# A change to a kernel

A Trainium2 kernel in raw Bass. Each change is traced through the code before it is run; then its result is given, and at the end why.

## The inputs

From the reference program:

~~~python
D_MODEL = 1024
BATCH = 1
SEQ = 512
DEPTH = 2
BLOCK_Q = 128
EPS = 1e-6
MLA_HEADS = 6
MLA_Q_LORA = 384
MLA_KV_LORA = 256
MLA_NOPE = 64
MLA_ROPE = 32
MLA_V = 64
ROPE_THETA = 10000.0
DSA_HEADS = 5
DSA_DIM = 64
IDX_HEADS = 8
IDX_DIM = 64
DSA_TOPK = 256
SB_HEADS = 5
SB_DIM = 64
REL_BUCKETS = 32
REL_MAX_DIST = 128
D_FF = -(-8 * D_MODEL // (3 * 256)) * 256
PLE_DIM = 256
MIX_WIDTH = MLA_HEADS * MLA_V + DSA_HEADS * DSA_DIM + SB_HEADS * SB_DIM
IN_SPLITS = (MLA_Q_LORA, MLA_KV_LORA, MLA_ROPE,
             DSA_HEADS * DSA_DIM, DSA_DIM, DSA_DIM,
             IDX_HEADS * IDX_DIM, IDX_DIM, IDX_HEADS,
             SB_HEADS * SB_DIM, SB_HEADS * SB_DIM, SB_HEADS * SB_DIM)
D_IN = sum(IN_SPLITS)
DEPTH_2 = 1
HEAD_DIM = 64
NSA_HEADS = 8
NSA_KV_HEADS = 2
SWA_HEADS = 8
SWA_KV_HEADS = 2
CMP_BLOCK = 32
CMP_STRIDE = 16
CMP_HIDDEN = 256
SLC_BLOCK = 64
N_SELECT = 16
NSA_WINDOW = 512
SWA_WINDOW = 128
Q_BLOCK = 128
RMS_EPS = 1e-6
NEG = -1e30
BIG = 1e30
def setup_inputs(seed=0):
    out = dict(first_inputs(seed))
    for name, value in second_inputs(seed + 1).items():
        if name != "x":
            out[name + "_2"] = value
    return out
def setup_inputs(seed=0):
    import zlib
    import numpy as np
    out = dict(_drawn_inputs(seed))
    spreads = {}
    factors = {'mla_q_norm': 7.504,
     'mla_kv_norm': 4.815,
     'ple_norm': 4.344,
     'b_ada_2': 4.056,
     'g_post_2': 2.675,
     'pe_cmp_k_2': 64.0,
     'pe_cmp_v_2': 8.0}
    for name, (base, spread) in spreads.items():
        noise = np.random.default_rng([zlib.crc32(name.encode()), seed]).standard_normal(out[name].shape)
        drawn = base * np.exp(spread * noise) if base else spread * noise
        out[name] = __import__('jax').numpy.asarray(drawn.astype(out[name].dtype))
    for name, factor in factors.items():
        out[name] = (out[name] * factor).astype(out[name].dtype)
    return out
~~~

## The kernel

This version passes the check below. Parts that the changes do not touch are left out, as marked.

~~~python
import numpy as np
import concourse.bass as bass
from concourse import mybir
F32 = mybir.dt.float32
F32R = mybir.dt.float32r
ALU = mybir.AluOpType
ACT = mybir.ActivationFunctionType
AX_X = mybir.AxisListType.X
P = 128
S = 512
NT = S // P
D = 1024
KD = D // P
# ... lines 14 to 16 left out
Q_LORA, KV_LORA, NOPE, ROPE, VDIM = 384, 256, 64, 32, 64
MLA_H, DSA_H, SB_H, IDX_H = 6, 5, 5, 8
HD = 64
# ... lines 20 to 25 left out
MIX_H = MLA_H + DSA_H + SB_H
BLK = 8
SLOTS = 3
NSA_H = 8
CB, CS, CH = 32, 16, 256
NC = (S - CB) // CS + 1
# ... lines 32 to 38 stand in the diff
    for u in range(n_units + lag):
        if u < n_units:
            order.append(("S", u))
        if u >= lag:
            order.append(("T", u - lag))
            if due is not None:
                order.append(("O", due))
                due = None
            if last_of_head(u - lag):
                due = u - lag
    if due is not None:
        order.append(("O", due))
    return order
def layer_groups():
# ... lines 53 to 65 stand in the diff
        for j in range(FJ):
            g += [("fg", f, j), ("fu", f, j)]
        g += [("fd", f, j) for j in range(KD)]
    g += [("norm", 4)]
# ... lines 70 to 85 left out
NORMS = [(0, KD, D), (KD, 3, Q_LORA), (KD + 3, 2, KV_LORA), (KD + 5, KD, D), (2 * KD + 5, KD, D)]
NORM_TILES = 3 * KD + 5
N_IX = (NT - 1) * IDX_H
MD_UNITS = [u for u in UNITS if HEADS[u[0]][0] != "s"]
# ... lines 90 to 95 stand in the diff
    norm_lo=NORM_TILES,
    iw_out=1, iq_out=4, dqik_out=3, c_out=5, dk_out=2, kr_step=3, kr_copied=2,
    ix_relu=N_IX, ix_acc=N_IX, ix_masked=NT - 1, topk_max=TOPK // 8 * (NT - 1), topk_cut=TOPK // 8 * (NT - 1),
    sel_out=NT - 1, mq_out=MLA_H, mk_out=MLA_H, mv_out=NT, dq_out=2, sqk_out=6, tv_out=NT,
    biased=N_DSA, masked=len(MD_UNITS), exped=len(MD_UNITS), inverted=len(MD_UNITS), scaled=len(MD_UNITS),
# ... lines 101 to 106 left out
def released(key):
# ... lines 108 to 114 left out
    if kind in ("S", "T"):
        u = key[1:]
        head, i = HEADS[n]
        if kind == "T":
# ... lines 119 to 130 stand in the diff
SLOPES = [2.0 ** (-8.0 * (n + 1) / NSA_H) for n in range(NSA_H)]
assert S // 64 <= 16
# ... lines 133 to 197 left out
def tail_blocks():
    up = lambda n: -(-n // BLK) * BLK
    n = 2 + KD * (2 + 4 + 2)
    n = up(n) + KD // 2 * BLK
    n += KD * (4 + 1 + 8) + KD * (2 * KD + 2 * 4) + KD * KD
# ... lines 203 to 211 stand in the diff
          out_t, layers=DEPTH):
    total_chunks = wstream.shape[0]
    layer_chunks = layer_blocks() // BLK
    sem_handles = {}
    def sem(name):
        if name not in sem_handles:
            sem_handles[name] = nc.semaphore(name).__enter__()
        return sem_handles[name]
    base = -(-nc.sbuf_base // 64) * 64
    cursor = [base]
    def sb(name, shape, dt=F32, offset=None):
        words = int(np.prod(shape[1:]))
        at_ = cursor[0] if offset is None else offset
        t = nc.alloc_sbuf_tensor_at(name, shape, dt, offset=at_)
        if offset is None:
            cursor[0] += -(-words * 4 // 32) * 32
        return t
# ... lines 229 to 233 left out
    act_hi = sb("act_hi", [P, KD, S], F32R)
    act_lo = sb("act_lo", [P, KD, S], F32R)
    norm_at = cursor[0]
    sq = sb("sq", [P, 2, S])
    ssum = sb("ssum", [P, S])
# ... lines 239 to 242 left out
    ones = sb("ones", [P, P])
# ... lines 244 to 256 left out
    cursor[0] += 4 * (5 * KD + NT * 3 * NSA_H)
    tail_region = cursor[0]
    bias = sb("bias", [P, DSA_H, S])
    region = cursor[0]
    rel_sb = sb("rel_sb", [REL_BUCKETS, DSA_H], offset=region)
    onehot = sb("onehot", [REL_BUCKETS, 640], offset=region + 64)
# ... lines 263 to 272 stand in the diff
    bq = sb("bq", [P, 3, S])
    bk = sb("bk", [P, 3, S])
    work = cursor[0]
    c_raw = sb("c_raw", [P, 5, S])
    c_hi = sb("c_hi", [P, 5, S], F32R)
    c_lo = sb("c_lo", [P, 5, S], F32R)
    top = cursor[0]
    cursor[0] = work
    xs = sb("xs", [P, 3, S])
# ... lines 282 to 288 stand in the diff
    ff_hi = sb("ff_hi", [P, FJ, S], F32R)
    ff_lo = sb("ff_lo", [P, FJ, S], F32R)
# ... lines 291 to 303 left out
    cursor[0] = tail_region
# ... lines 305 to 332 left out
    cursor[0] = tail_work
# ... lines 334 to 337 left out
    cursor[0] = w1_at
# ... lines 339 to 342 left out
    cursor[0] = qb_at + 8 * KB
# ... lines 344 to 356 left out
        def at(self, name, count):
            return sem(name), self.n * PER.get(name, 0) + count
        def psum(self, *key):
            bank, place, _ = LAYER_GROUPS[key]
            return banks[bank], (sem("psum_ready"), self.n * n_groups + place)
    class Tail(Layer):
# ... lines 363 to 368 stand in the diff
        return (0, t + 1) if SUBS[sub][0] != "swa" else (max(t - 1, 0), min(t, 1) + 1)
    def half(i):
        return slice(64 * (i % 2), 64 * (i % 2) + 64)
    @block.sync
    def _(sp):
        for dst, src in ((g_sb, gains), (eye, c_eye), (rope_q, c_rope_q), (rope_k, c_rope_k),
                         (causal, c_causal), (strict, c_strict)):
            sp.dma_start(dst[:], src).then_inc(sem("consts_in"), 16)
# ... lines 377 to 396 left out
    def _(pool):
        pool.memset(ones[:], 1.0).then_inc(sem("ones_set"), 1)
        pool.memset(eps_col[:], EPS).then_inc(sem("eps_set"), 1)
        def split(s, count, used):
# ... lines 401 to 404 left out
            pool.tensor_scalar(w_hi[s][:], raw[s][:], 1.0, 0.0, ALU.mult, ALU.add).then_inc(sem("split_hi"), 1)
# ... lines 406 to 420 left out
    def _(pe):
        stream = {"block": 0, "pending": 0}
        def finish(ins, last):
            if last:
                ins.then_inc(sem("psum_ready"), 1)
            elif stream["pending"]:
                ins.then_inc(sem("chunk_used"), stream["pending"])
                stream["pending"] = 0
            return ins
# ... lines 430 to 460 left out
        def linear(L, key, tiles, ready=None):
            acc = open_group(L, key)
            n = len(tiles)
            for k, (hi, lo) in enumerate(tiles):
                if ready is not None:
                    pe.wait_ge(*ready(k))
                wh, wl = next_block()
                finish(pe.matmul(acc[:], wh, hi, start=k == 0, stop=False), False)
                finish(pe.matmul(acc[:], wh, lo, start=False, stop=False), False)
                ins = pe.matmul(acc[:], wl, hi, start=False, stop=k == n - 1)
                end_block()
                finish(ins, k == n - 1)
        def tiles_of(hi, lo, n, first=0):
            return [(hi[:, k, :], lo[:, k, :]) for k in range(first, first + n)]
        def token_major(L, kind, hi, lo, n, first=0, per_chunk=2, n_blocks=3):
            accs = [open_group(L, (kind, t)) for t in range(NT)]
            align()
            for k in range(n):
                wh, wl = next_block(n_blocks)
                for t in range(NT):
                    cols = slice(t * P, t * P + P)
                    o = accs[t][:, 0:n_blocks * P]
                    a_hi, a_lo = hi[:, first + k, cols], lo[:, first + k, cols]
                    finish(pe.matmul(o, a_hi, wh, start=k == 0, stop=False), False)
                    finish(pe.matmul(o, a_lo, wh, start=False, stop=False), False)
                    ins = pe.matmul(o, a_hi, wl, start=False, stop=k == n - 1)
# ... lines 487 to 497 stand in the diff
                acc = open_group(L, ("S", i, t))
                cols = slice(t * P, t * P + P)
                if kind == "m":
                    pe.wait_ge(*L.at("mq_out", n + 1))
                    pe.wait_ge(*L.at("mk_out", n + 1))
# ... lines 503 to 514 stand in the diff
                kind, n = HEADS[i]
                acc = open_group(L, ("T", i, t))
                if kind == "s":
# ... lines 518 to 524 stand in the diff
            def output(i):
                kind, n = HEADS[i]
                acc = open_group(L, ("O", i))
                if kind == "s":
                    pe.wait_ge(*L.at("pt_dve", SB_AT[i, NT - 1] + 1))
                else:
                    pe.wait_ge(*L.at("pt_act", MD_AT[i, NT - 1] + 1))
                if kind == "m":
                    pe.wait_ge(*L.at("mv_out", NT))
                else:
                    pe.wait_ge(*L.at("tv_out", NT))
                for k in range(NT):
                    if kind == "m":
                        v = mv[:, k, n * VDIM:(n + 1) * VDIM]
                    elif kind == "d":
                        v = tv[:, k, 0:HD]
                    else:
                        v = tv[:, k, HD * (1 + n):HD * (2 + n)]
                    finish(pe.matmul(acc[half(i), k * P:S], v, pt[:, i % 2, k, k * P:S], start=k == 0,
# ... lines 544 to 549 stand in the diff
                else:
                    output(UNITS[u][0])
# ... lines 552 to 558 left out
        for layer in range(layers):
            L = Layer(layer)
            stream["block"] = layer * layer_chunks * BLK
            hn = tiles_of(act_hi, act_lo, KD)
            norm_sum(L, 0)
            acc = open_group(L, ("iw", 0))
            pe.wait_ge(*L.at("norm_lo", KD))
# ... lines 566 to 576 left out
            for j in range(4):
                linear(L, ("iq", j), hn)
            linear(L, ("dqik", 0), hn)
            for j in range(3):
                linear(L, ("cq", j), hn)
# ... lines 582 to 589 stand in the diff
                    pe.wait_ge(*L.at("dqik_out", 3))
# ... lines 591 to 609 stand in the diff
            norm_sum(L, 3)
            for f in range(FG):
                for j in range(FJ):
                    ready = (lambda k: L.at("norm_lo", NORMS[3][0] + k + 1)) if f == j == 0 else None
                    linear(L, ("fg", f, j), hn, ready)
                    linear(L, ("fu", f, j), hn)
# ... lines 616 to 628 left out
        L = Tail(layers)
        stream["block"] = layers * layer_chunks * BLK
        acc = open_group(L, ("mod", 0))
# ... lines 632 to 639 left out
        acc = open_group(L, ("gw", 0))
# ... lines 641 to 651 left out
        hn = tiles_of(act_hi, act_lo, KD)
# ... lines 653 to 672 left out
        acc = open_group(L, ("kcT", 0))
# ... lines 674 to 676 left out
        acc = open_group(L, ("vcT", 0))
# ... lines 678 to 695 left out
        def t_scores(i, t):
            b, j, e = SUBS[i]
            acc = open_group(L, ("S", i, t))
            first, n = keys_of(i, t)
# ... lines 700 to 704 left out
            if b == "swa":
                head = j + 4 * e
# ... lines 707 to 715 left out
        def t_output(i):
# ... lines 717 to 719 left out
            if b == "sel" and e == 0:
                pe.wait_ge(sem("vc_out"), 4)
                pe.wait_ge(sem("c_pt"), NT)
                rows = half(j)
# ... lines 724 to 726 left out
            if b == "swa":
                for t in range(NT):
                    first, n = keys_of(i, t)
# ... lines 730 to 756 left out
        acc = open_group(L, ("norm", 2))
# ... lines 758 to 760 left out
    def _(act):
        def use_exp_ln():
            act.preload_act_table_set("natural_log_exp_and_others")
        def squares(L, i, src, ready):
            first, n, _ = NORMS[i]
            for k in range(n):
# ... lines 767 to 773 stand in the diff
            ps, ready = L.psum("norm", i)
            act.wait_ge(*ready)
            if i or L.n:
                act.wait_ge(*L.at("norm_x", first))
            act.activation(rstd[:], ps[:], ACT.Ln, bias=eps_col[:], scale=1.0 / dim).then_inc(sem("norm_ln"), 1)
            act.wait_ge(*L.at("norm_ln", i + 1))
            act.activation(rstd[:], rstd[:], ACT.Exp, scale=-0.5).then_inc(sem("norm_rstd"), 1)
            for k in range(n):
                act.wait_ge(*L.at("norm_x", first + k + 1))
                act.activation(hi[:, first_tile + k, :], xn[:, (first + k) % 2, :], ACT.Copy)\
                    .then_inc(sem("norm_hi"), 1)
        def take(L, key, name, pairs, scale=1.0):
            ps, ready = L.psum(*key)
            act.wait_ge(*ready)
            for dst, rows in pairs:
                act.activation(dst, ps[rows, :], ACT.Copy, scale=scale).then_inc(sem(name), 1)
        full, lower, upper = slice(0, P), slice(0, 64), slice(64, P)
# ... lines 791 to 799 left out
        for layer in range(layers):
            L = Layer(layer)
            use_exp_ln()
            if layer == 0:
                squares(L, 0, lambda k: h[:, k, :], lambda k: (sem("x_in"), 16))
# ... lines 805 to 809 left out
            act.activation(iw_w[:].rearrange("p t h -> p (t h)"), ps[:, 0:NT * IDX_H], ACT.Copy,
                           scale=IDX_H ** -0.5).then_inc(sem("iw_out"), 1)
# ... lines 812 to 815 left out
            act.activation(dq[lower, 2, :], ps[lower, :], ACT.Copy, scale=-HD ** -0.5).then_inc(sem("dqik_out"), 1)
            act.activation(ik[lower, :], ps[upper, :], ACT.Copy).then_inc(sem("dqik_out"), 1)
            act.activation(ik[upper, :], ps[upper, :], ACT.Copy).then_inc(sem("dqik_out"), 1)
            for j in range(3):
                take(L, ("cq", j), "c_out", [(c_raw[:, j, :], full)])
            for j in range(2):
                take(L, ("ckv", j), "c_out", [(c_raw[:, 3 + j, :], full)])
            ps, ready = L.psum("x", 0)
# ... lines 824 to 874 stand in the diff
                    act.wait_ge(*L.at("inverted", n - 3))
                act.activation(pr[:, u % 3, 0:width(t)], xs[:, u % 3, 0:width(t)], ACT.Exp,
                               bias=stat_min[:, n % 4:n % 4 + 1], scale=-1.0,
                               accum_out=stat_sum[:, n % 4:n % 4 + 1]).then_inc(sem("exped"), 1)
            def stick_logs(i, t):
# ... lines 880 to 888 left out
                act.activation(b, b, ACT.Exp, scale=-1.0).then_inc(sem("sb_exp"), 1)
                act.wait_ge(*L.at("sb_exp", n + 1))
# ... lines 891 to 897 stand in the diff
                    .then_inc(sem("sb_w"), 1)
            def probs_out(i, t):
                ps, ready = L.psum("T", i, t)
                act.wait_ge(*ready)
                if t == 0 and i >= 2:
                    act.wait_ge(*L.psum("O", i - 2)[1])
                act.activation(pt[:, i % 2, 0:t + 1, t * P:t * P + P],
                               ps[:, 0:width(t)].rearrange("p (k q) -> p k q", q=P), ACT.Copy)\
                    .then_inc(sem("pt_act"), 1)
            def head_out(i):
                ps, ready = L.psum("O", i)
                act.wait_ge(*ready)
                act.activation(act_hi[half(i), i // 2, :], ps[half(i), :], ACT.Copy).then_inc(sem("o_hi"), 1)
            for kind, u in attention_order(len(UNITS), lambda u: UNITS[u][1] == NT - 1):
# ... lines 912 to 917 stand in the diff
                        pi, ptt = UNITS[u - 1]
                        if HEADS[pi][0] == "s":
# ... lines 920 to 933 left out
            act.activation(pp_hi[:], p_raw[:], ACT.Copy).then_inc(sem("p_hi"), 1)
# ... lines 935 to 937 left out
            for f in range(FG):
                for j in range(FJ):
# ... lines 940 to 946 left out
                    act.activation(ff_hi[:, j, :], ffx[:, n % 2, :], ACT.Copy).then_inc(sem("ff_hi"), 1)
# ... lines 948 to 961 left out
        L = Tail(layers)
        use_exp_ln()
        def t_squares(i, src, ready):
            for k in range(KD):
# ... lines 966 to 968 left out
                act.activation(sq[:, k % 2, :], src(k), ACT.Square).then_inc(sem("t_sq"), 1)
        def t_rstd(i):
            ps, ready = L.psum("norm", i)
            act.wait_ge(*ready)
            act.activation(rstd[:], ps[:], ACT.Ln, bias=eps_col[:], scale=1.0 / D).then_inc(sem("t_ln"), 1)
            act.wait_ge(sem("t_ln"), i + 1)
            act.activation(rstd[:], rstd[:], ACT.Exp, scale=-0.5).then_inc(sem("t_rstd"), 1)
# ... lines 976 to 991 left out
        ps, ready = L.psum("gw", 0)
# ... lines 993 to 1015 left out
        ps, ready = L.psum("kcT", 0)
# ... lines 1017 to 1020 left out
        ps, ready = L.psum("vcT", 0)
# ... lines 1022 to 1039 left out
        for kind, u in attention_order(len(TUNITS), lambda u: TUNITS[u][1] == NT - 1):
            i, t = TUNITS[u]
            b, j, e = SUBS[i]
            first, n = keys_of(i, t)
            if kind == "S":
# ... lines 1045 to 1050 left out
                act.activation(pr2[:, u % 3, 0:w], xs2[:, u % 3, 0:w], ACT.Exp, bias=stat_min[:, u % 4:u % 4 + 1],
                               scale=-1.0, accum_out=stat_sum[:, u % 4:u % 4 + 1]).then_inc(sem("t_exped"), 1)
            elif kind == "T":
                ps, ready = L.psum("T", i, t)
                act.wait_ge(*ready)
                if t == 0 and i >= 2:
                    act.wait_ge(*L.psum("O", i - 2)[1])
                act.activation(pt2[:, i % 2, first:first + n, t * P:t * P + P],
                               ps[:, 0:n * P].rearrange("p (k q) -> p k q", q=P), ACT.Copy).then_inc(sem("t_pt"), 1)
            elif e == 1 and b != "sel":
                ps, ready = L.psum("O", i)
                act.wait_ge(*ready)
                act.activation((qb if b == "swa" else qa)[:, j, :], ps[:], ACT.Copy).then_inc(sem("heads_out"), 1)
        for j in range(8):
# ... lines 1065 to 1070 left out
            act.activation(u_hi[:, j, :], ux[:, j % 2, :], ACT.Copy).then_inc(sem("u_hi"), 1)
        for j in range(KD):
# ... lines 1073 to 1079 left out
            act.activation(y_hi[:, j, :], yx[:, 2 + j % 2, :], ACT.Copy).then_inc(sem("y_hi"), 1)
        use_exp_ln()
        for j in range(KD):
# ... lines 1083 to 1086 left out
            act.activation(sq[:, j % 2, :], y2[:, j, :], ACT.Square).then_inc(sem("t_sq"), 1)
        t_rstd(2)
    @block.vector
# ... lines 1090 to 1106 stand in the diff
            dve.wait_ge(*L.at("norm_rstd", i + 1))
            def low(k):
                dve.wait_ge(*L.at("norm_hi", first + k + 1))
                dve.tensor_tensor(lo[:, first_tile + k, :], xn[:, (first + k) % 2, :],
                                  hi[:, first_tile + k, :].bitcast(F32), ALU.subtract).then_inc(sem("norm_lo"), 1)
            for k in range(n):
                if first + k >= 2 or L.n:
                    dve.wait_ge(*L.at("norm_lo", first + k - 1))
                dve.scalar_tensor_tensor(xn[:, (first + k) % 2, :], src(k), g_sb[:, g0 + k:g0 + k + 1], rstd[:],
                                         ALU.mult, ALU.mult).then_inc(sem("norm_x"), 1)
                if k:
                    low(k - 1)
            low(n - 1)
# ... lines 1120 to 1138 left out
        for layer in range(layers):
            L = Layer(layer)
            sums(L, 0)
            normed(L, 0, lambda k: h[:, k, :], act_lo, act_hi)
            ps, ready = L.psum("x", 0)
            dve.wait_ge(*ready)
            dve.tensor_tensor(kr[64:96, 0, :], ps[64:96, :], rope_k[64:96, :], ALU.mult).then_inc(sem("kr_step"), 1)
# ... lines 1146 to 1161 stand in the diff
                        dve.tensor_scalar(isc[:, t - 1, 0:w], relu[:, u % 2, 0:w], col, None, ALU.mult)\
                            .then_inc(sem("ix_acc"), 1)
                    else:
# ... lines 1165 to 1178 stand in the diff
                for t in range(1, NT):
                    if r:
                        dve.wait_ge(*L.at("topk_cut", n + t - 1 - (NT - 1) + 1))
                    dve.max(top8[:, t - 1, :], isc[:, t - 1, 0:width(t)]).then_inc(sem("topk_max"), 1)
# ... lines 1183 to 1186 left out
                n += NT - 1
            for t in range(1, NT):
# ... lines 1189 to 1197 stand in the diff
                    free_x(*UNITS[u - 3])
                if n >= 4:
                    dve.wait_ge(*L.at("exped", n - 3))
                x = xs[:, u % 3, 0:w]
                least = stat_min[:, n % 4:n % 4 + 1]
                src = ps[:, 0:w]
# ... lines 1204 to 1210 stand in the diff
                dve.tensor_tensor_reduce(out=x, in0=src, in1=mask, scale=1.0, scalar=3e38, op0=ALU.add, op1=ALU.min,
                                         accum_out=least).then_inc(sem("masked"), 1)
            def free_x(i, t):
                if HEADS[i][0] == "s":
                    dve.wait_ge(*L.at("sb_w", SB_AT[i, t] + 1))
# ... lines 1216 to 1222 stand in the diff
                inv = stat_inv[:, n % 4:n % 4 + 1]
                dve.reciprocal(inv, stat_sum[:, n % 4:n % 4 + 1]).then_inc(sem("inverted"), 1)
                dve.wait_ge(*L.at("inverted", n + 1))
# ... lines 1226 to 1232 stand in the diff
                x, b = xs[:, u % 3, 0:w], z1[:, n % 2, 0:w]
                dve.wait_ge(*L.at("sb_ln", n + 1))
                dve.scalar_tensor_tensor(x, ps[:, 0:w], 0.0, b, ALU.max, ALU.add).then_inc(sem("sb_neg"), 1)
# ... lines 1236 to 1239 left out
                dve.tensor_tensor(x, ps[:, 0:w], b, ALU.subtract).then_inc(sem("sb_log"), 1)
# ... lines 1241 to 1243 left out
            def probs_out(i, t):
                ps, ready = L.psum("T", i, t)
                dve.wait_ge(*ready)
                if t == 0 and i >= 2:
                    dve.wait_ge(*L.psum("O", i - 2)[1])
                dve.tensor_copy(pt[:, i % 2, 0:t + 1, t * P:t * P + P],
                                ps[:, 0:width(t)].rearrange("p (k q) -> p k q", q=P)).then_inc(sem("pt_dve"), 1)
            if layer == 0:
                dve.wait_ge(sem("bias_in"), 16 * DSA_H)
            for kind, u in attention_order(len(UNITS), lambda u: UNITS[u][1] == NT - 1):
# ... lines 1254 to 1259 stand in the diff
                    if u and HEADS[UNITS[u - 1][0]][0] != "s" and not stick:
                        softmax_scale(*UNITS[u - 1])
                    if u == len(UNITS) - 1 and not stick:
                        softmax_scale(i, t)
                elif kind == "T":
                    if stick:
                        probs_out(i, t)
                else:
                    dve.wait_ge(*L.at("o_hi", i + 1))
                    dve.tensor_tensor(act_lo[half(i), i // 2, :], L.psum("O", i)[0][half(i), :],
                                      act_hi[half(i), i // 2, :].bitcast(F32), ALU.subtract).then_inc(sem("o_lo"), 1)
            def add_to_h(key, name, j):
                ps, ready = L.psum(*key)
                dve.wait_ge(*ready)
                dve.tensor_tensor(h[:, j, :], h[:, j, :], ps[:], ALU.add).then_inc(sem(name), 1)
            def sum_of(i, k):
                first, n, _ = NORMS[i]
                b = sq[:, (first + k) % 2, :]
                dve.wait_ge(*L.at("norm_sq", first + k + 1))
                if k:
                    dve.wait_ge(*L.at("norm_sum", first + k))
                    dve.tensor_tensor(ssum[:], ssum[:], b, ALU.add).then_inc(sem("norm_sum"), 1)
                else:
                    dve.tensor_copy(ssum[:], b).then_inc(sem("norm_sum"), 1)
# ... lines 1284 to 1290 left out
            dve.tensor_tensor(pp_lo[:], p_raw[:], pp_hi[:].bitcast(F32), ALU.subtract).then_inc(sem("p_lo"), 1)
# ... lines 1292 to 1314 left out
            for j in range(KD):
# ... lines 1316 to 1321 left out
                dve.tensor_tensor(h[:, j, :], h[:, j, :], ffx[:, j % 2, :], ALU.add).then_inc(sem("h_ple"), 1)
        L = Tail(layers)
        def t_sums(i):
            for k in range(KD):
                dve.wait_ge(sem("t_sq"), i * KD + k + 1)
                if k:
                    dve.wait_ge(sem("t_sum"), i * KD + k)
                    dve.tensor_tensor(ssum[:], ssum[:], sq[:, k % 2, :], ALU.add).then_inc(sem("t_sum"), 1)
                else:
                    if i:
                        dve.wait_ge(*L.psum("norm", i - 1)[1])
                    dve.tensor_copy(ssum[:], sq[:, 0, :]).then_inc(sem("t_sum"), 1)
        ps, ready = L.psum("mod", 0)
# ... lines 1335 to 1368 left out
        for n, name in enumerate(("kc", "vc")):
            ps, ready = L.psum(name, 0)
            dve.wait_ge(*ready)
            for g in range(2):
                for e in range(2):
                    src = ps[half(g), :]
                    src = bass.AP(src.tensor, src.offset + e, [src.ap[0], [2, CB // 2], [CS, NC]])
# ... lines 1376 to 1403 left out
        def t_mask(i, t):
# ... lines 1405 to 1413 left out
            head = j + 4 * e
# ... lines 1415 to 1454 left out
        for j in range(KD):
# ... lines 1456 to 1463 left out
            dve.tensor_tensor(yx[:, 2 + j % 2, :], yx[:, 0, :], yx[:, 1, :], ALU.add).then_inc(sem("y_out"), 1)
# ... lines 1465 to 1469 left out
        for k in range(KD):
# ... lines 1471 to 1475 left out
            dve.tensor_tensor(h[:, k, :], h[:, k, :], xn[:, k % 2, :], ALU.add).then_inc(sem("x_final"), 1)
# ... lines 1477 to 1502 left out
def layer_stream(w_in, w_uq, w_ukv, w_o, w_gate, w_up, w_down, w_pg, w_pp):
    cuts = np.cumsum([0, Q_LORA, KV_LORA, ROPE, DSA_H * HD, HD, HD, IDX_H * HD, HD, IDX_H,
                      SB_H * HD, SB_H * HD, SB_H * HD])
    cq, ckv, kr, dq, dk, dv, iq, ik, iw, sq, sk, sv = [w_in[:, a:b] for a, b in zip(cuts[:-1], cuts[1:])]
    swap = np.r_[ROPE // 2:ROPE, 0:ROPE // 2]
    out = [pad_cols(np.concatenate(blocks(iw), 1))]
    def tile(w):
        out.extend(blocks(w))
    def tiles(w):
        for j in range(w.shape[1] // P):
            tile(w[:, j * P:(j + 1) * P])
    def rows(w, per_chunk=2):
        padded(out)
        for k, b in enumerate(blocks(w)):
            out.extend(b[:, j * P:(j + 1) * P] for j in range(w.shape[1] // P))
            if k % per_chunk == per_chunk - 1:
                padded(out)
        padded(out)
    tiles(iq)
    tile(np.concatenate([dq[:, 4 * HD:], ik], 1))
# ... lines 1523 to 1540 stand in the diff
        for j in range(f * FJ, (f + 1) * FJ):
# ... lines 1542 to 1550 left out
def tail_stream(w_in, w_o_nsa, w_o_swa, w_out):
# ... lines 1552 to 1558 left out
    def tiles(w):
        for j in range(w.shape[1] // P):
            out.extend(blocks(w[:, j * P:(j + 1) * P]))
# ... lines 1562 to 1638 left out
~~~

## The check

Each version is built for the chip and then run in the instruction-level simulator with its race detector on. The run must end, and the outputs must be finite and agree with the reference within bounds. A version can fail by a data race, a semaphore race, a deadlock, NaN or inf, wrong values, a read of memory that it has not written, or a refusal by the build. The simulator fills memory that was never written with NaN and refuses most reads of bytes that still belong to an earlier tile.

## Change 1, to the kernel above

~~~diff
--- before.py
+++ after.py
@@ -32,7 +32,10 @@
 NCP = 32
 HEADS = [("m", 0), ("s", 0), ("m", 1), ("s", 1), ("m", 2), ("s", 2), ("m", 3), ("s", 3),
          ("m", 4), ("s", 4), ("m", 5), ("d", 0), ("d", 1), ("d", 2), ("d", 3), ("d", 4)]
-UNITS = [(i, t) for i in range(MIX_H) for t in range(NT)]
+UNITS = [(i + e, t) for i in range(0, MIX_H, 2) for t in range(NT) for e in range(2)]
+UNIT_AT = {u: n for n, u in enumerate(UNITS)}
+FILL = {1: ("uq", 1), 3: ("sq", 1), 6: ("sk", 1), 9: ("uq", 2), 12: ("uk", 1), 17: ("s4", 0), 20: ("uq", 3),
+        25: ("uk", 2), 27: ("uq", 4), 29: ("dq", 0), 33: ("uq", 5), 36: ("dq", 1)}
 LAG = 2
 def attention_order(n_units, last_of_head, lag=LAG):
     order, due = [], None
@@ -53,13 +56,13 @@
     g = [("norm", 0), ("iw", 0)]
     g += [("iq", j) for j in range(4)] + [("dqik", 0)]
     g += [("cq", j) for j in range(3)] + [("ckv", j) for j in range(2)] + [("x", 0)]
-    g += [("norm", 1), ("norm", 2)]
-    g += [("ix", t, h) for t in range(1, NT) for h in range(IDX_H)]
-    g += [("uq", h) for h in range(MLA_H)] + [("uk", j) for j in range(3)] + [("uv", t) for t in range(NT)]
-    g += [("dq", j) for j in range(2)] + [("sq", j) for j in range(2)] + [("sk", j) for j in range(2)] + [("s4", 0)]
-    g += [("tv", t) for t in range(NT)]
-    g += [(k, *UNITS[u]) if k != "O" else (k, UNITS[u][0])
-          for k, u in attention_order(len(UNITS), lambda u: UNITS[u][1] == NT - 1)]
+    for t in range(1, NT):
+        g += [("ix", t, h) for h in range(IDX_H)] + ([("norm", t)] if t < 3 else [])
+    g += [("tv", t) for t in range(NT)] + [("sq", 0), ("sk", 0), ("uk", 0)] + [("uv", t) for t in range(NT)] + [("uq", 0)]
+    for k, u in attention_order(len(UNITS), lambda u: UNITS[u][1] == NT - 1):
+        if k == "S" and u in FILL:
+            g.append(FILL[u])
+        g.append((k, *UNITS[u]) if k != "O" else (k, UNITS[u][0]))
     g += [("wo", j) for j in range(KD)]
     g += [("norm", 3)]
     for f in range(FG):
@@ -90,6 +93,7 @@
 SB_UNITS = [u for u in UNITS if HEADS[u[0]][0] == "s"]
 MD_AT = {u: n for n, u in enumerate(MD_UNITS)}
 SB_AT = {u: n for n, u in enumerate(SB_UNITS)}
+D_AT = {u: n for n, u in enumerate(u for u in UNITS if HEADS[u[0]][0] == "d")}
 N_DSA = DSA_H * NT
 PER = dict(
     norm_sq=NORM_TILES, norm_sum=NORM_TILES, norm_ln=5, norm_rstd=5, norm_x=NORM_TILES, norm_hi=NORM_TILES,
@@ -119,12 +123,12 @@
             return [("pt_dve", SB_AT[u] + 1) if head == "s" else ("pt_act", MD_AT[u] + 1)]
         if head == "s":
             return [("sb_log", SB_AT[u] + 1)]
-        return [("masked", MD_AT[u] + 1) if head == "m" else ("biased", i * NT + u[1] + 1)]
+        return [("masked", MD_AT[u] + 1) if head == "m" else ("biased", D_AT[u] + 1)]
     return [{
         "iw": ("iw_out", 1), "iq": ("iq_out", n + 1), "dqik": ("dqik_out", 3), "cq": ("c_out", n + 1),
         "ckv": ("c_out", n + 4), "ix": ("ix_relu", (n - 1) * IDX_H + key[-1] + 1),
         "uq": ("mq_out", n + 1), "uk": ("mk_out", 2 * n + 2), "uv": ("mv_out", n + 1), "dq": ("dq_out", n + 1),
-        "sq": ("sqk_out", n + 1), "sk": ("sqk_out", n + 3), "s4": ("sqk_out", 6), "tv": ("tv_out", n + 1),
+        "sq": ("sqk_out", 2 * n + 1), "sk": ("sqk_out", 2 * n + 2), "s4": ("sqk_out", 6), "tv": ("tv_out", n + 1),
         "wo": ("h_wo", n + 1), "fg": ("silu_out", n * FJ + key[-1] + 1), "fu": ("ff_out", n * FJ + key[-1] + 1),
         "fd": ("h_ffn", n * KD + key[-1] + 1), "pp": ("ple_out", n + 1), "pg": ("sig_out", n + 1),
     }[kind]]
@@ -203,9 +207,9 @@
     return -(-up(n) // (BLK * SLOTS)) * BLK * SLOTS
 def layer_blocks():
     up = lambda n: -(-n // BLK) * BLK
-    n = 1 + 4 * KD + KD + 5 * KD + KD
-    n = up(n + 3 * MLA_H + 2 * 3) + BLK
-    n += 7 * KD + KD // 2 * BLK
+    n = up(1 + 4 * KD + KD + 5 * KD + KD) + KD // 2 * BLK
+    n = up(n + 2 * KD + 2) + BLK
+    n += 3 * MLA_H + 2 * 2 + 5 * KD
     return up(n + KD * KD + FG * (2 * FJ * KD + KD * FJ) + KD * (2 + KD))
 def build(nc, x_t, p_t, wstream, gains, rel_bias, c_rope_q, c_rope_k, c_onehot, c_eye, c_causal, c_strict,
           w_ada, w_cmp1, w_cmp2, pe_t, sinks, c_alibi, c_window, c_cmp, c_seen,
@@ -263,10 +267,14 @@
     rows_sb = sb("rows_sb", [DSA_H, 640], offset=region + 64 + 4 * 640)
     mq = sb("mq", [P, MLA_H, S])
     mk = sb("mk", [P, MLA_H, S])
+    relu = sb("relu", [P, 2, S], offset=cursor[0])
     mv = sb("mv", [P, NT, MLA_H * VDIM])
     dq = sb("dq", [P, 3, S])
     dk = sb("dk", [P, S])
+    tv_at = cursor[0]
     tv = sb("tv", [P, NT, HD * (1 + SB_H)])
+    sq_c = sb("sq_c", [P, 2, S], offset=tv_at)
+    ssum_c = sb("ssum_c", [P, S], offset=tv_at + 2 * 4 * S)
     share = cursor[0]
     iq = sb("iq", [P, 4, S], offset=share)
     ik = sb("ik", [P, S], offset=share + 4 * 4 * S)
@@ -282,7 +290,6 @@
     z1 = sb("z1", [P, 2, S])
     pr = sb("pr", [P, 3, S])
     pt = sb("pt", [P, 2, NT, S])
-    relu = z1
     kr = sb("kr", [P, 2, S], offset=work + 5 * 4 * S * 3)
     top = max(top, cursor[0], work + 5 * 4 * S * 3 + 2 * 4 * S)
     cursor[0] = region
@@ -363,6 +370,8 @@
         def psum(self, *key):
             bank, place, _ = TAIL_GROUPS[key]
             return banks[bank], (sem("psum_ready"), self.n * n_groups + place)
+    def norm_space(i):
+        return (sq_c, ssum_c) if i in (1, 2) else (sq, ssum)
     def width(t):
         return (t + 1) * P
     def keys_of(sub, t):
@@ -487,11 +496,18 @@
                     finish(ins, k == n - 1)
                 if k % per_chunk == per_chunk - 1 or k == n - 1:
                     align()
+        def one_linear(L, name, j):
+            if name == "uq":
+                linear(L, (name, j), tiles_of(c_hi, c_lo, 3), lambda k: L.at("norm_lo", KD + k + 1))
+            elif name == "uk":
+                linear(L, (name, j), tiles_of(c_hi, c_lo, 2, 3), lambda k: L.at("norm_lo", KD + 3 + k + 1))
+            else:
+                linear(L, (name, j), tiles_of(act_hi, act_lo, KD))
         def norm_sum(L, i):
             first, n, _ = NORMS[i]
             acc = open_group(L, ("norm", i))
             pe.wait_ge(*L.at("norm_sum", first + n))
-            finish(pe.matmul(acc[:], ones[:], ssum[:], start=True, stop=True), True)
+            finish(pe.matmul(acc[:], ones[:], norm_space(i)[1][:], start=True, stop=True), True)
         def attention(L):
             def scores(i, t):
                 kind, n = HEADS[i]
@@ -503,12 +519,13 @@
                     pe.wait_ge(*L.at("kr_copied", 2))
                     q, k = mq[:, n, cols], mk[:, n, 0:width(t)]
                 elif kind == "d":
-                    pe.wait_ge(*L.at("dq_out", 2))
+                    if n < 4:
+                        pe.wait_ge(*L.at("dq_out", n // 2 + 1))
                     pe.wait_ge(*L.at("dqik_out", 3))
                     pe.wait_ge(*L.at("dk_out", 2))
                     q, k = dq[half(n), n // 2, cols], dk[half(n), 0:width(t)]
                 else:
-                    pe.wait_ge(*L.at("sqk_out", 6))
+                    pe.wait_ge(*L.at("sqk_out", 2 * (n // 2) + 2))
                     q, k = bq[half(n), n // 2, cols], bk[half(n), n // 2, 0:width(t)]
                 finish(pe.matmul(acc[:, 0:width(t)], q, k, start=True, stop=True), True)
             def transpose(i, t):
@@ -518,7 +535,7 @@
                     pe.wait_ge(*L.at("sb_w", SB_AT[i, t] + 1))
                 else:
                     pe.wait_ge(*L.at("scaled", MD_AT[i, t] + 1))
-                src = pr[:, (i * NT + t) % 3, :]
+                src = pr[:, UNIT_AT[i, t] % 3, :]
                 for k in range(t + 1):
                     cols = slice(k * P, k * P + P)
                     finish(pe.transpose(acc[:, cols], src[:, cols], eye[:]), k == t)
@@ -544,6 +561,8 @@
                                      stop=k == NT - 1), k == NT - 1)
             for kind, u in attention_order(len(UNITS), lambda u: UNITS[u][1] == NT - 1):
                 if kind == "S":
+                    if u in FILL:
+                        one_linear(L, *FILL[u])
                     scores(*UNITS[u])
                 elif kind == "T":
                     transpose(*UNITS[u])
@@ -582,8 +601,6 @@
             for j in range(2):
                 linear(L, ("ckv", j), hn)
             linear(L, ("x", 0), hn)
-            norm_sum(L, 1)
-            norm_sum(L, 2)
             for t in range(1, NT):
                 for n in range(IDX_H):
                     acc = open_group(L, ("ix", t, n))
@@ -591,19 +608,14 @@
                     pe.wait_ge(*L.at("iq_out", 4))
                     finish(pe.matmul(acc[:, 0:width(t)], iq[half(n), n // 2, t * P:t * P + P],
                                      ik[half(n), 0:width(t)], start=True, stop=True), True)
-            for n in range(MLA_H):
-                linear(L, ("uq", n), tiles_of(c_hi, c_lo, 3), lambda k: L.at("norm_lo", KD + k + 1))
-            for j in range(3):
-                linear(L, ("uk", j), tiles_of(c_hi, c_lo, 2, 3), lambda k: L.at("norm_lo", KD + 3 + k + 1))
+                if t < 3:
+                    norm_sum(L, t)
+            token_major(L, "tv", act_hi, act_lo, KD)
+            one_linear(L, "sq", 0)
+            one_linear(L, "sk", 0)
+            one_linear(L, "uk", 0)
             token_major(L, "uv", c_hi, c_lo, 2, 3)
-            for j in range(2):
-                linear(L, ("dq", j), hn)
-            for j in range(2):
-                linear(L, ("sq", j), hn)
-            for j in range(2):
-                linear(L, ("sk", j), hn)
-            linear(L, ("s4", 0), hn)
-            token_major(L, "tv", act_hi, act_lo, KD)
+            one_linear(L, "uq", 0)
             attention(L)
             for j in range(KD):
                 linear(L, ("wo", j), hn, lambda k: L.at("o_lo", 2 * k + 2))
@@ -767,7 +779,7 @@
                 act.wait_ge(*ready(k))
                 if first + k >= 2 or L.n:
                     act.wait_ge(*L.at("norm_sum", first + k - 1))
-                act.activation(sq[:, (first + k) % 2, :], src(k), ACT.Square)\
+                act.activation(norm_space(i)[0][:, (first + k) % 2, :], src(k), ACT.Square)\
                     .then_inc(sem("norm_sq"), 1)
         def norm_rest(L, i, hi, first_tile=0):
             first, n, dim = NORMS[i]
@@ -824,51 +836,58 @@
             act.wait_ge(*ready)
             act.activation(dk[lower, :], ps[lower, :], ACT.Copy).then_inc(sem("dk_out"), 1)
             act.activation(dk[upper, :], ps[lower, :], ACT.Copy).then_inc(sem("dk_out"), 1)
-            squares(L, 1, lambda k: c_raw[:, k, :], lambda k: L.at("c_out", k + 1))
-            norm_rest(L, 1, c_hi, 0)
-            squares(L, 2, lambda k: c_raw[:, 3 + k, :], lambda k: L.at("c_out", 4 + k))
-            norm_rest(L, 2, c_hi, 3)
-            act.wait_ge(*L.at("kr_step", 3))
-            for r in (64, 96):
-                act.activation(mk[r:r + 32, :, :], kr[64:96, 0, :].unsqueeze(1).broadcast_to([32, MLA_H, S]),
-                               ACT.Copy).then_inc(sem("kr_copied"), 1)
-            u = 0
-            for t in range(1, NT):
+            def index_relu(t):
                 for n in range(IDX_H):
+                    u = (t - 1) * IDX_H + n
                     ps, ready = L.psum("ix", t, n)
                     act.wait_ge(*ready)
                     if u >= 2:
                         act.wait_ge(*L.at("ix_acc", u - 1))
                     act.activation(relu[:, u % 2, 0:width(t)], ps[:, 0:width(t)], ACT.Relu)\
                         .then_inc(sem("ix_relu"), 1)
-                    u += 1
-            for j in range(3):
-                take(L, ("uk", j), "mk_out", [(mk[lower, 2 * j, :], lower), (mk[lower, 2 * j + 1, :], upper)])
+            def projection_out(name, j):
+                if name == "uk":
+                    take(L, ("uk", j), "mk_out", [(mk[lower, 2 * j, :], lower), (mk[lower, 2 * j + 1, :], upper)])
+                elif name == "dq":
+                    take(L, ("dq", j), "dq_out", [(dq[:, j, :], full)], -HD ** -0.5)
+                elif name == "sq":
+                    take(L, ("sq", j), "sqk_out", [(bq[:, j, :], full)], HD ** -0.5)
+                elif name == "sk":
+                    take(L, ("sk", j), "sqk_out", [(bk[:, j, :], full)])
+                elif name == "s4":
+                    take(L, ("s4", 0), "sqk_out", [(bq[lower, 2, :], lower)], HD ** -0.5)
+                    take(L, ("s4", 0), "sqk_out", [(bk[lower, 2, :], upper)])
+            squares(L, 1, lambda k: c_raw[:, k, :], lambda k: L.at("c_out", k + 1))
+            index_relu(1)
+            norm_rest(L, 1, c_hi, 0)
+            squares(L, 2, lambda k: c_raw[:, 3 + k, :], lambda k: L.at("c_out", 4 + k))
+            index_relu(2)
+            norm_rest(L, 2, c_hi, 3)
+            act.wait_ge(*L.at("kr_step", 3))
+            for r in (64, 96):
+                act.activation(mk[r:r + 32, :, :], kr[64:96, 0, :].unsqueeze(1).broadcast_to([32, MLA_H, S]),
+                               ACT.Copy).then_inc(sem("kr_copied"), 1)
+            index_relu(3)
+            act.wait_ge(*L.at("norm_sum", KD + 5))
+            for t in range(NT):
+                ps, ready = L.psum("tv", t)
+                act.wait_ge(*ready)
+                act.activation(tv[:, t, :], ps[:, 0:HD * (1 + SB_H)], ACT.Copy).then_inc(sem("tv_out"), 1)
+            projection_out("sq", 0)
+            projection_out("sk", 0)
+            projection_out("uk", 0)
+            act.wait_ge(*L.at("ix_acc", N_IX))
             for t in range(NT):
                 ps, ready = L.psum("uv", t)
                 act.wait_ge(*ready)
                 act.activation(mv[:, t, :], ps[:, 0:MLA_H * VDIM], ACT.Copy).then_inc(sem("mv_out"), 1)
-            for j in range(2):
-                take(L, ("dq", j), "dq_out", [(dq[:, j, :], full)], -HD ** -0.5)
-            for j in range(2):
-                take(L, ("sq", j), "sqk_out", [(bq[:, j, :], full)], HD ** -0.5)
-            for j in range(2):
-                take(L, ("sk", j), "sqk_out", [(bk[:, j, :], full)])
-            ps, ready = L.psum("s4", 0)
-            act.wait_ge(*ready)
-            act.activation(bq[lower, 2, :], ps[lower, :], ACT.Copy, scale=HD ** -0.5).then_inc(sem("sqk_out"), 1)
-            act.activation(bk[lower, 2, :], ps[upper, :], ACT.Copy).then_inc(sem("sqk_out"), 1)
-            for t in range(NT):
-                ps, ready = L.psum("tv", t)
-                act.wait_ge(*ready)
-                act.activation(tv[:, t, :], ps[:, 0:HD * (1 + SB_H)], ACT.Copy).then_inc(sem("tv_out"), 1)
             def before_scores_out(i, t):
-                u = i * NT + t
+                u = UNIT_AT[i, t]
                 if u >= 3:
                     act.wait_ge(*L.psum("T", *UNITS[u - 3])[1])
             def softmax_exp(i, t):
                 n = MD_AT[i, t]
-                u = i * NT + t
+                u = UNIT_AT[i, t]
                 before_scores_out(i, t)
                 act.wait_ge(*L.at("masked", n + 1))
                 if n >= 4:
@@ -891,7 +910,7 @@
                 act.activation(b, b, ACT.Ln, bias=1.0).then_inc(sem("sb_ln"), 1)
             def stick_exp(i, t):
                 n = SB_AT[i, t]
-                u = i * NT + t
+                u = UNIT_AT[i, t]
                 before_scores_out(i, t)
                 act.wait_ge(*L.at("sb_masked", n + 1))
                 act.activation(pr[:, u % 3, 0:width(t)], xs[:, u % 3, 0:width(t)], ACT.Exp)\
@@ -912,6 +931,8 @@
                 i, t = UNITS[u]
                 stick = HEADS[i][0] == "s"
                 if kind == "S":
+                    if u in FILL:
+                        projection_out(*FILL[u])
                     if stick:
                         stick_logs(i, t)
                     if u >= 1:
@@ -1090,17 +1111,18 @@
     def _(dve):
         def sums(L, i):
             first, n, _ = NORMS[i]
+            squares, total = norm_space(i)
             for k in range(n):
-                b = sq[:, (first + k) % 2, :]
+                b = squares[:, (first + k) % 2, :]
                 dve.wait_ge(*L.at("norm_sq", first + k + 1))
                 if k:
                     dve.wait_ge(*L.at("norm_sum", first + k))
-                    dve.tensor_tensor(ssum[:], ssum[:], b, ALU.add).then_inc(sem("norm_sum"), 1)
+                    dve.tensor_tensor(total[:], total[:], b, ALU.add).then_inc(sem("norm_sum"), 1)
                 else:
                     if i or L.n:
                         Lp, ip = (L, i - 1) if i else (Layer(L.n - 1), 4)
                         dve.wait_ge(*Lp.psum("norm", ip)[1])
-                    dve.tensor_copy(ssum[:], b).then_inc(sem("norm_sum"), 1)
+                    dve.tensor_copy(total[:], b).then_inc(sem("norm_sum"), 1)
         def normed(L, i, src, lo, hi, first_tile=0):
             first, n, _ = NORMS[i]
             g0 = L.n * GAIN_PER_LAYER + first
@@ -1146,16 +1168,10 @@
             dve.tensor_tensor(kr[64:96, 1, :], ps[96:128, :], rope_k[96:128, :], ALU.mult).then_inc(sem("kr_step"), 1)
             dve.wait_ge(*L.at("kr_step", 2))
             dve.tensor_tensor(kr[64:96, 0, :], kr[64:96, 0, :], kr[64:96, 1, :], ALU.add).then_inc(sem("kr_step"), 1)
-            sums(L, 1)
-            normed(L, 1, lambda k: c_raw[:, k, :], c_lo, c_hi, 0)
-            sums(L, 2)
-            normed(L, 2, lambda k: c_raw[:, 3 + k, :], c_lo, c_hi, 3)
-            dve.wait_ge(*L.at("norm_lo", KD + 5))
-            dve.wait_ge(*L.at("iw_out", 1))
-            u = 0
-            for t in range(1, NT):
+            def index_sum(t):
                 w = width(t)
                 for n in range(IDX_H):
+                    u = (t - 1) * IDX_H + n
                     dve.wait_ge(*L.at("ix_relu", u + 1))
                     col = iw_w[:, t, n:n + 1]
                     if n == 0:
@@ -1165,14 +1181,21 @@
                         dve.wait_ge(*L.at("ix_acc", u))
                         dve.scalar_tensor_tensor(isc[:, t - 1, 0:w], relu[:, u % 2, 0:w], col, isc[:, t - 1, 0:w],
                                                  ALU.mult, ALU.add).then_inc(sem("ix_acc"), 1)
-                    u += 1
-                dve.wait_ge(*L.at("ix_acc", u))
+                dve.wait_ge(*L.at("ix_acc", t * IDX_H))
                 dve.tensor_tensor(isc[:, t - 1, w - P:w], isc[:, t - 1, w - P:w], causal[:, S - P:S], ALU.subtract)\
                     .then_inc(sem("ix_masked"), 1)
-            for n in range(MLA_H):
+            def rotated_query(n):
                 ps, ready = L.psum("uq", n)
                 dve.wait_ge(*ready)
                 dve.tensor_tensor(mq[:, n, :], ps[:], rope_q[:], ALU.mult).then_inc(sem("mq_out"), 1)
+            sums(L, 1)
+            dve.wait_ge(*L.at("iw_out", 1))
+            index_sum(1)
+            normed(L, 1, lambda k: c_raw[:, k, :], c_lo, c_hi, 0)
+            sums(L, 2)
+            index_sum(2)
+            normed(L, 2, lambda k: c_raw[:, 3 + k, :], c_lo, c_hi, 3)
+            index_sum(3)
             n = 0
             dve.wait_ge(*L.at("ix_masked", NT - 1))
             for r in range(TOPK // 8):
@@ -1189,9 +1212,10 @@
                 dve.wait_ge(*L.at("topk_cut", n - (NT - 1) + t))
                 dve.tensor_scalar(isc[:, t - 1, 0:width(t)], isc[:, t - 1, 0:width(t)], -2e38, BIG,
                                   ALU.is_gt, ALU.mult).then_inc(sem("sel_out"), 1)
+            rotated_query(0)
             def softmax_mask(i, t):
                 kind, m = HEADS[i]
-                n, u, w = MD_AT[i, t], i * NT + t, width(t)
+                n, u, w = MD_AT[i, t], UNIT_AT[i, t], width(t)
                 ps, ready = L.psum("S", i, t)
                 dve.wait_ge(*ready)
                 if u >= 3:
@@ -1204,7 +1228,7 @@
                 mask = causal[:, S - w:S]
                 if kind == "d":
                     dve.tensor_tensor(x, src, bias[:, m, 0:w][:, ::-1], ALU.add).then_inc(sem("biased"), 1)
-                    dve.wait_ge(*L.at("biased", m * NT + t + 1))
+                    dve.wait_ge(*L.at("biased", D_AT[i, t] + 1))
                     src = x
                     if t:
                         mask = isc[:, t - 1, 0:w]
@@ -1216,7 +1240,7 @@
                 else:
                     dve.wait_ge(*L.at("exped", MD_AT[i, t] + 1))
             def softmax_scale(i, t):
-                n, u, w = MD_AT[i, t], i * NT + t, width(t)
+                n, u, w = MD_AT[i, t], UNIT_AT[i, t], width(t)
                 dve.wait_ge(*L.at("exped", n + 1))
                 if n >= 4:
                     dve.wait_ge(*L.at("scaled", n - 3))
@@ -1226,7 +1250,7 @@
                 dve.tensor_scalar(pr[:, u % 3, 0:w], pr[:, u % 3, 0:w], inv, None, ALU.mult)\
                     .then_inc(sem("scaled"), 1)
             def stick_sums(i, t):
-                n, u, w = SB_AT[i, t], i * NT + t, width(t)
+                n, u, w = SB_AT[i, t], UNIT_AT[i, t], width(t)
                 ps, _ = L.psum("S", i, t)
                 if u >= 3:
                     free_x(*UNITS[u - 3])
@@ -1254,6 +1278,8 @@
                 i, t = UNITS[u]
                 stick = HEADS[i][0] == "s"
                 if kind == "S":
+                    if u in FILL and FILL[u][0] == "uq":
+                        rotated_query(FILL[u][1])
                     if u and HEADS[UNITS[u - 1][0]][0] != "s" and stick:
                         softmax_scale(*UNITS[u - 1])
                     (stick_sums if stick else softmax_mask)(i, t)
@@ -1523,18 +1549,24 @@
     tiles(cq)
     tiles(ckv)
     tile(np.concatenate([dk, kr, kr[:, swap]], 1))
+    rows(np.concatenate([dv, sv], 1))
     uq = w_uq.reshape(Q_LORA, MLA_H, NOPE + ROPE)
-    for n in range(MLA_H):
-        r = uq[:, n, NOPE:]
-        tile(np.concatenate([uq[:, n, :NOPE], r, r[:, swap]], 1))
     ukv = w_ukv.reshape(KV_LORA, MLA_H, NOPE + VDIM)
-    tiles(ukv[:, :, :NOPE].reshape(KV_LORA, -1))
+    def projection(name, j):
+        if name == "uq":
+            r = uq[:, j, NOPE:]
+            tile(np.concatenate([uq[:, j, :NOPE], r, r[:, swap]], 1))
+        elif name == "uk":
+            tile(ukv[:, 2 * j:2 * j + 2, :NOPE].reshape(KV_LORA, P))
+        elif name == "s4":
+            tile(np.concatenate([sq[:, 4 * HD:], sk[:, 4 * HD:]], 1))
+        else:
+            tile({"dq": dq, "sq": sq, "sk": sk}[name][:, j * P:(j + 1) * P])
+    for name in ("sq", "sk", "uk"):
+        projection(name, 0)
     rows(ukv[:, :, NOPE:].reshape(KV_LORA, -1))
-    tiles(dq[:, :4 * HD])
-    tiles(sq[:, :4 * HD])
-    tiles(sk[:, :4 * HD])
-    tile(np.concatenate([sq[:, 4 * HD:], sk[:, 4 * HD:]], 1))
-    rows(np.concatenate([dv, sv], 1))
+    for name, j in [("uq", 0)] + [FILL[u] for u in sorted(FILL)]:
+        projection(name, j)
     first = {"m": 0, "d": MLA_H, "s": MLA_H + DSA_H}
     tiles(np.concatenate([w_o[(first[k] + n) * HD:(first[k] + n + 1) * HD] for k, n in HEADS]))
     for f in range(FG):
~~~

### Trace

1. Hunks in order.
 - UNITS becomes pairs of heads interleaved, with UNIT_AT and FILL (12 projections moved inside attention).
 - layer_groups is reordered: norms 1 and 2 sit among the ix groups, and "tv", "sq" 0, "sk" 0, "uk" 0, "uv", "uq" 0 precede attention.
 - D_AT is added, and released() uses it for "biased" and new counts for sqk_out.
 - layer_blocks is recounted.
 - SBUF: relu moves from z1 to the start of mv; sq_c and ssum_c lie on tv.
 - norm_space selects the norm buffers.
 - PE gains one_linear, new waits on dq_out and sqk_out, and pr slots by UNIT_AT.
 - ACT gains index_relu and projection_out; tv and uv evacuations move.
 - DVE gains index_sum and rotated_query, with index work spread between the norms.
 - layer_stream emits weights in the new order.

2. UNITS. u=0 is (0,0), u=1 is (1,0), u=7 is (1,3), u=8 is (2,0), u=9 is (3,0), u=63 is (15,3). Each head's t still ascends, and heads finish in order, two adjacent: (0,3) is u=6 and (1,3) is u=7. In attention_order the due head 0, set after T6, is emitted as O(0) just after T7, before due becomes head 1. No head is dropped.

3. Counts. "sq" j releases at 2j+1 and "sk" j at 2j+2; ACT takes sq0, sk0, then sq1 (u=3), sk1 (u=6), then s4 twice (u=17), giving 1, 2, 3, 4, 5, 6. Stick head n waits 2*(n//2)+2: 2, 4 or 6. dq 0 comes at u=29 and dq 1 at u=36, giving 1 and 2. Heads d0 and d1 start at u=41 and u=48. The mq counts 1 to 6 follow the uq order 0, 1, 2, 3, 4, 5. These agree.

4. Weight blocks. The first part is 1+32+8+40+8=89, padded to 96, plus KD//2*BLK=32, giving 128. Then 2*8+2=18 makes 146, padded to 152, plus 8 for uv. Fill blocks: uq 0 to 5 is 18, uk 1 and 2 is 4, and sq1, sk1, s4, dq0, dq1 are 5*8=40. The formula has 3*6+4+40. The stream's order matches FILL sorted by u. This closes.

5. Do sq_c and ssum_c collide with tv? tv holds 4*384*4 = 6144 bytes; sq_c is 4096 and ssum_c 2048, an exact fit. ACT writes tv after `act.wait_ge(*L.at("norm_sum", KD + 5))`, so DVE has finished reading sq_c, and after the tv PSUM is ready, which PE signals after the norm 2 matmul that reads ssum_c. The Trainium skill's TensorE page states matmuls complete in program order, so that read is over.

6. Does relu collide with mv? relu is 4096 bytes inside mv's 6144. ACT writes mv only after `act.wait_ge(*L.at("ix_acc", N_IX))`, when DVE has read every relu slot. That closes.

7. Which buffers do the moved projections read? `one_linear` for "uq" reads `tiles_of(c_hi, c_lo, 3)` and for "uk" `tiles_of(c_hi, c_lo, 2, 3)`. Previously all of these ran before attention(L). Now uq 1 to 5 and uk 1, 2 run at u=1, 9, 20, 27, 33 and 12, 25, inside it. So the lifetime of c_hi and c_lo reaches into attention, and their addresses matter.

8. Addresses relative to `work`, per partition, S=512. c_raw takes 5*512*4=10240 bytes: 0 to 10240. c_hi: 10240 to 20480. c_lo: 20480 to 30720. Then `cursor[0] = work` and xs takes 6144 bytes: 0 to 6144; z1 4096: 6144 to 10240; pr 6144: 10240 to 16384; pt 2*4*2048=16384: 16384 to 32768. The diff removes only `relu = z1` here. So pr[:, s, :] is exactly c_hi[:, s, :] for s = 0, 1, 2; pt[:, 0, 0:2] is c_hi[:, 3:5]; c_lo lies entirely inside pt.

9. Does the first fill survive? At u=1 PE runs uq 1, then S(1,0). ACT issues the exp of unit 0 at S u=0, behind `masked` of that unit and ahead of stick_logs of unit 1; whether the write of pr[:, 0, 0:128] precedes uq 1's read is not decided here. The exp of unit 0 in any case happens before T(0,0), since PE's transpose waits `scaled`, which follows `exped`.

10. Second fill, u=9, ("uq", 2). PE order: S8, T6, uq 2, S9, T7. T0 came long before, so c_hi[:, 0, 0:128] already holds probabilities of unit 0, and c_hi[:, 1] and [:, 2] hold those of later units. uq 2 therefore multiplies attention probabilities instead of the normalised latent; its only ready wait is norm_lo at KD+k+1, satisfied since the norm. mq[:, 2, :] is wrong on every schedule.

11. Is the overwrite ordered with the read as well? ACT at S u=8 issues the exp of unit 7, a stick unit, writing `pr[:, u % 3, 0:width(t)]` = pr[:, 1, 0:512], the bytes of c_hi[:, 1, :]. Its waits are `before_scores_out`, which needs T of unit 4, and sb_masked for unit 7. Neither names uq 2. On the other side, PE passes T6 on `scaled` of unit 6, which DVE issues before stick_sums(7); nothing makes PE see sb_w of unit 7 until T7, after uq 2. open_group, whose body is left out, waits for a former occupant of the bank; by released() that is a score, pt or projection release, and no entry there names sb_w or exped. So ACT's write of pr[:, 1] and PE's read of c_hi[:, 1] run with no order either way.

12. Other fills repeat it. uk 1 at u=12 reads c_hi[:, 3:5], bytes of pt[:, 0, 0:2], which probs_out fills for head 0 onward; c_lo, read by uq, lies under pt[:, 0, 2:4] and pt[:, 1]. uq 3 at u=20 reads pr slots that DVE's softmax_scale and ACT's exps keep writing.

13. Remaining: in rotated_query only DVE reads uq PSUM; projection_out on ACT skips "uq", so there is one consumer. index_sum's u=(t-1)*8+n keeps ix_acc at 8, 16, 24, and ix_masked follows each. norm_sum wait k-1 still guards sq_c slots: for norm 2, first tile 11 uses slot 1 after norm_sum 10. These close.

14. Weighing: steps 8 to 11 show both stale contents (wrong queries and keys for MLA heads) and unordered accesses to the same SBUF bytes between ACT and PE. With the race detector on, the unordered pair should be reported during the run, before outputs are compared. The forecast is a data race on the c_hi/c_lo bytes under pr and pt, with wrong values as the result that would otherwise appear.

Verdict before the run: it fails with a data race (chance of passing: 3 in 100).

### Result

The version read memory that it had not written, or went out of bounds.

~~~text
RuntimeError: Attempt to read data for sbuf tensor c_hi_98 (id: 55) accessed memory that's potentially conflicting with
  - pr_102 (line 229, 
~~~

## Trying a fix

Steps 7 to 12 found it: the refused read of c_hi_98 (id 55) names pr_102; line 229 stands beside pr_102, where the message is cut. The same slip remains for act_hi and act_lo: s4 and dq project after head_out overwrites them. Earlier projections suffice without extra space.

~~~diff
--- before.py
+++ after.py
@@ -35,6 +35,5 @@
 UNITS = [(i + e, t) for i in range(0, MIX_H, 2) for t in range(NT) for e in range(2)]
 UNIT_AT = {u: n for n, u in enumerate(UNITS)}
-FILL = {1: ("uq", 1), 3: ("sq", 1), 6: ("sk", 1), 9: ("uq", 2), 12: ("uk", 1), 17: ("s4", 0), 20: ("uq", 3),
-        25: ("uk", 2), 27: ("uq", 4), 29: ("dq", 0), 33: ("uq", 5), 36: ("dq", 1)}
+FILL = {1: ("uk", 1), 2: ("uk", 2), 3: ("sq", 1), 5: ("sk", 1), 6: ("s4", 0), 7: ("dq", 0), 8: ("dq", 1)}
 LAG = 2
 def attention_order(n_units, last_of_head, lag=LAG):
@@ -59,5 +58,6 @@
     for t in range(1, NT):
         g += [("ix", t, h) for h in range(IDX_H)] + ([("norm", t)] if t < 3 else [])
-    g += [("tv", t) for t in range(NT)] + [("sq", 0), ("sk", 0), ("uk", 0)] + [("uv", t) for t in range(NT)] + [("uq", 0)]
+    g += [("tv", t) for t in range(NT)] + [("sq", 0), ("sk", 0), ("uk", 0)] + [("uv", t) for t in range(NT)]
+    g += [("uq", n) for n in range(MLA_H)]
     for k, u in attention_order(len(UNITS), lambda u: UNITS[u][1] == NT - 1):
         if k == "S" and u in FILL:
@@ -616,5 +616,6 @@
             one_linear(L, "uk", 0)
             token_major(L, "uv", c_hi, c_lo, 2, 3)
-            one_linear(L, "uq", 0)
+            for n in range(MLA_H):
+                one_linear(L, "uq", n)
             attention(L)
             for j in range(KD):
@@ -1213,5 +1214,6 @@
                 dve.tensor_scalar(isc[:, t - 1, 0:width(t)], isc[:, t - 1, 0:width(t)], -2e38, BIG,
                                   ALU.is_gt, ALU.mult).then_inc(sem("sel_out"), 1)
-            rotated_query(0)
+            for n in range(MLA_H):
+                rotated_query(n)
             def softmax_mask(i, t):
                 kind, m = HEADS[i]
@@ -1279,6 +1281,4 @@
                 stick = HEADS[i][0] == "s"
                 if kind == "S":
-                    if u in FILL and FILL[u][0] == "uq":
-                        rotated_query(FILL[u][1])
                     if u and HEADS[UNITS[u - 1][0]][0] != "s" and stick:
                         softmax_scale(*UNITS[u - 1])
@@ -1566,5 +1566,5 @@
         projection(name, 0)
     rows(ukv[:, :, NOPE:].reshape(KV_LORA, -1))
-    for name, j in [("uq", 0)] + [FILL[u] for u in sorted(FILL)]:
+    for name, j in [("uq", n) for n in range(MLA_H)] + [FILL[u] for u in sorted(FILL)]:
         projection(name, j)
     first = {"m": 0, "d": MLA_H, "s": MLA_H + DSA_H}
~~~

All uq reads now precede S(0,0), whose result gates the first write of pr. The uk reads at units 1 and 2 precede T(0,0), which gates pt; the act_hi readers end at unit 8, before O(0). Block totals, sqk_out and mq_out counts stay, and no memory is added. The left-out bank assignment and stick waits could still hide a deadlock or race under the interleaved heads, but passing is more likely. Chance of passing: 80 in 100.

The patched version passed the check.

The run confirms that the patched version passes the check; it was not run on a chip. The patch cures both overlaps: `uq` finishes before the first score, `uk` before pt is written, and `s4` and `dq` before `O(0)`. It gives up the five `uq` fills inside attention and moves the others, except `sq` 1, to earlier units. The run did not test the act_hi part alone, so that part is not proven. One sentence before the patch needs correcting: `head_out` overwrites only `act_hi`; `act_lo` is overwritten by the DVE's `tensor_tensor` that waits on `o_hi`.

## Why change 1 failed

The check's own rule decides: most reads of bytes now held under another tensor are refused, and this matmul's read of c_hi was. `xs`, `pr` and `pt` may share addresses with the latent buffers only if each of their writes comes after the last read of the latent bytes that it covers. Before the change all `uq` and `uk` products stood ahead of `attention(L)`, so PE order and the waits behind the first score gave that. A chip would be harmed too: the overwrite is in the code, so the queries would be wrong (not run).

The trace in hindsight. Steps 7, 8 and 10 reach the cause. Step 10 names the wrong unit for tile 0: T6, which PE has passed by then, waits `scaled` of unit 6, and 6 % 3 is 0, so c_hi tile 0 holds the results of unit 6, no longer those of unit 0; the conclusion stands. Step 14 ranks it wrongly: it says the unordered pair "should be reported during the run, before outputs are compared", and does not name the refusal. Step 10 already had a read of bytes held by pr on every schedule, which the check's refusal covers. Step 11's claim of "no order either way" rests on the unprinted `open_group` and bank map; it is likely at most, and no run shows it. In the patched version the `uq` reads precede S(0,0), so that pair is gone.

Step 7 followed only the moved reads of c_hi and c_lo. No step visited the moved reads of act_hi in `tiles_of(act_hi, act_lo, KD)`. `head_out` writes `act_hi[half(i), i // 2, :]`, and O(0) comes after S9, so s4 at u=17 and dq at 29 and 36 would read attention outputs: wrong values, not run. The patched version puts the last of these reads at u=8.

To carry over. When work is moved into a later phase, compute the byte range of every operand it reads and list what that phase writes there, both through overlapping offsets and through the same tensor. When a read is certain to meet another tensor's bytes, rank the checker's refusal above a race that is only possible.
